# A change to a kernel

A Trainium2 kernel in raw Bass. Each change is traced through the code before it is run; then its result is given, and at the end why.

## The inputs

From the reference program:

~~~python
D_MODEL = 2048
BATCH = 1
SEQ = 256
DEPTH = 2
CHUNK = 64
QBLOCK = 128
N_A_LAYERS = DEPTH // 2
N_B_LAYERS = DEPTH - N_A_LAYERS
EXPAND = 2
W_A = EXPAND * D_MODEL
POOL_WINDOWS = (2, 4, 8, 16)
N_POOL_GROUPS = len(POOL_WINDOWS)
G_A = W_A // N_POOL_GROUPS
N_HEADS = 16
QK_NOPE = 128
QK_ROPE = 64
QK_HEAD = QK_NOPE + QK_ROPE
V_HEAD = 128
KV_LORA = 512
Q_LORA = 512
W_B = N_HEADS * V_HEAD
ROPE_THETA = 10000.0
EPS = 1e-6
DEPTH_2 = 1
HEAD_DIM = 64
A_HEADS = 16
A_KV_HEADS = 2
WINDOW = 128
BLOCK = 128
B_HEADS = 16
KV_RANK = 256
IDX_HEADS = 16
IDX_DIM = 64
TOPK_MAX = 256
NUM_BUCKETS = 32
MAX_DISTANCE = 128
D_FF = 5632
CONV_WIDTH = 3
NEG_INF = -1e30
IDX_SCALE = IDX_DIM ** -0.5 * IDX_HEADS ** -0.5
MIX_WIDTH = (A_HEADS + B_HEADS) * HEAD_DIM
A_Q = A_HEADS * HEAD_DIM
A_KV = A_KV_HEADS * HEAD_DIM
B_Q = B_HEADS * HEAD_DIM
I_Q = IDX_HEADS * IDX_DIM
IN_WIDTH = A_Q + 2 * A_KV + B_Q + KV_RANK + I_Q + IDX_DIM + IDX_HEADS
_drawn_inputs = setup_inputs
def setup_inputs(seed=0):
    out = dict(first_inputs(seed))
    for name, value in second_inputs(seed + 1).items():
        if name != "x":
            out[name + "_2"] = value
    return out
def setup_inputs(seed=0):
    import zlib
    import numpy as np
    out = dict(_drawn_inputs(seed))
    spreads = {}
    factors = {'a_norm_g': 3.294,
     'a_scale': 4.562,
     'kv_norm_g': 8.0,
     'kv_latent_g': 8.0,
     'k_norm_g': 8.0,
     'b_norm_g': 8.0,
     'b_q_latent_g': 8.0,
     'b_q_norm_g': 8.0,
     'norm_attn_2': 17.196,
     'attn_sinks_2': 64.0,
     'kv_norm_2': 64.0,
     'norm_ffn_2': 33.792,
     'conv_b_2': 62.104,
     'norm_final_2': 7.812,
     'b_mod_2': 3.54,
     'rel_bias_2': 8.0}
    for name, (base, spread) in spreads.items():
        noise = np.random.default_rng([zlib.crc32(name.encode()), seed]).standard_normal(out[name].shape)
        drawn = base * np.exp(spread * noise) if base else spread * noise
        out[name] = __import__('jax').numpy.asarray(drawn.astype(out[name].dtype))
    for name, factor in factors.items():
        out[name] = (out[name] * factor).astype(out[name].dtype)
    return out
~~~

## The kernel

This version passes the check below. Parts that the changes do not touch are left out, as marked.

~~~python
from contextlib import ExitStack
import numpy as np
import concourse.bass as bass
from concourse import mybir
F32 = mybir.dt.float32
F32R = mybir.dt.float32r
I32 = mybir.dt.int32
ALU = mybir.AluOpType
ACT = mybir.ActivationFunctionType
AX = mybir.AxisListType
P = 128
TOK = 256
HALVES = TOK // P
D = 2048
KD = D // P
# ... lines 16 to 22 left out
HEADS = 16
# ... lines 24 to 27 left out
HD = 64
TILES = HEADS * HD // P
# ... lines 30 to 34 left out
DFF = 5632
KF = DFF // P
FBLOCKS = DFF // 512
IDX_SCALE = HD ** -0.5 * HEADS ** -0.5
COL_QA, COL_KA, COL_VA, COL_QB, COL_C, COL_QI, COL_KW = 0, 1024, 1152, 1280, 2304, 2560, 3584
# ... lines 40 to 46 stand in the diff
SLAB_N = 512
SLAB = SLAB_K * SLAB_N
SC = P + TOK
V_A_NORM, V_A_SCALE, V_KV_NORM, V_KV_LAT, V_B_NORM, V_Q_LAT = 0, 16, 48, 64, 68, 84
V_NORM_ATTN, V_C, V_KV_NORM2, V_KN, V_QN, V_KR, V_QR, V_KRS, V_QRS = 88, 104, 120, 122, 123, 124, 125, 126, 127
V_BMOD, V_NORM_FFN, V_NORM_FIN, V_CONV, V_CONVB = 128, 224, 240, 256, 256 + 3 * KF
V_ROWS = V_CONVB + KF
# ... lines 54 to 58 left out
def constants():
    q = np.arange(P)[:, None]
    parts = {}
    parts["ident"] = np.eye(P)
# ... lines 63 to 88 left out
    cols, at = {}, 0
# ... lines 90 to 94 left out
LOW, MOD_AT, W_AT, MID, H_AT, FAR = 16512, 73824, 82048, 114816, 148288, 181056
MOD_RING = 3
MOD_RAW_AT = SB_END - MOD_RING * 4096
GROUP_AT = [0] + [40 + 56 * g for g in range(GROUPS)]
GATE_AT = [16, 72, 128, 168]
GATED_AT = [40, 96, 152, 192]
# ... lines 101 to 109 stand in the diff
        due = max(due, x + min(y - x, (n - a) * (y - x) // (b - a))) if n >= a else due
    return due
def pair_at(n):
    return PAIRS_AT + 8 * n
def is_query(k):
    return PAIRS_AT <= k < OUT_AT and (k - PAIRS_AT) % 8 in (2, 3)
def ff_at(i):
    return FF_AT + (16 + 24 * (i - 1) if i else 0)
class Count:
# ... lines 119 to 124 left out
    def total(self):
        return self.k
# ... lines 127 to 130 left out
def two_block_kernel(nc, t, out, cols):
    fixed = ExitStack()
    with fixed:
        def home(start, end):
            at = [start]
            def sb(name, shape, dt=F32):
                tile = nc.alloc_sbuf_tensor_at(name, shape, dt, offset=at[0])
                at[0] += -(-4 * int(np.prod(shape[1:])) // 32) * 32
                assert at[0] <= end, (name, at[0], end)
                return tile
            return sb
        def sem(name):
            return fixed.enter_context(nc.semaphore(name))
        low = home(LOW, MOD_AT)
        xT = low("xT", [P, KD, TOK])
# ... lines 146 to 148 left out
        vec = low("vec", [P, V_ROWS])
# ... lines 150 to 156 left out
        silu_c = low("silu_c", [P, KD])
# ... lines 158 to 165 left out
        x_inv = low("x_inv", [P, HALVES])
# ... lines 167 to 172 left out
        h_hi = h_sb("h_hi", [P, KD, TOK], F32R)
        h_lo = h_sb("h_lo", [P, KD, TOK], F32R)
# ... lines 175 to 181 left out
        side = fixed.enter_context(nc.psum_tensor("side", [P, 2, 512], F32))
# ... lines 183 to 190 left out
        rows = [mid(f"vec_rows{s}", [P, P]) for s in range(4)]
# ... lines 192 to 200 left out
        hk_hi = home(FAR, FAR + 16384)("hk_hi", [P, KD, TOK], F32R)
        hk_lo = home(MID, MID + 16384)("hk_lo", [P, KD, TOK], F32R)
        mid = home(MID, H_AT)
# ... lines 204 to 208 left out
        k_squares = home(MID + 16384, H_AT)
        k_sq = [k_squares(f"k_sq{m}", [P, 4, TOK]) for m in range(4)]
        mid = far = home(FAR, FAR + 16384)
# ... lines 212 to 225 left out
        vs = [far(f"vs{s}", [P, HALVES, 2 * VD]) for s in range(2)]
        angle = [a[:, :] for a in (sin, cos, rms_std, rms_inv)]
        far = home(FAR + 16384, MOD_RAW_AT - 1024)
# ... lines 229 to 231 left out
        q_lo = far("q_lo", [P, 4, TOK], F32R)
        m_kinv = far("m_kinv", [P, 2 * TOK])
        mid = home(MID, H_AT)
# ... lines 235 to 241 stand in the diff
        ki_dup = sin
        ka_dup = far("ka_dup", [P, 2, TOK])
        va_tok = rms_inv[:, :].rearrange("p (h d) -> p h d", h=HALVES)
        wi_tok = far("wi_tok", [P, HALVES, HEADS])
        probT = [far(f"probT{s}", [P, 2, SC]) for s in range(2)]
        idx, idx_work = probT[0][:, 0, :], probT[1][:, 0, :]
        top8 = far("top8", [P, HALVES, 8])
        quota = far("quota", [P, HALVES])
# ... lines 250 to 256 left out
        vb_tok = home(MOD_RAW_AT, SB_END)("vb_tok", [P, HALVES, HEADS * HD])
        mid, far = home(MID, H_AT), home(FAR, SB_END)
# ... lines 259 to 261 left out
        y_tok = [mid(f"y_tok{m}", [P, HALVES, 512]) for m in range(4)]
# ... lines 263 to 265 left out
        raw_landed = [sem(f"raw_landed{s}") for s in range(RING)]
        hi_ready = sem("hi_ready")
        lo_ready = sem("lo_ready")
        slab_used = sem("slab_used")
        acc_taken = [sem(f"acc_taken{s}") for s in range(2)]
        ident_in, table_in, vec_in, rel_in, pos_in, bias_in, bias_out, sinks_in = map(sem, (
# ... lines 272 to 278 stand in the diff
        x_ready = sem("x_ready")
        x_squared, x_meaned, x_diag, x_spread = map(sem, ("x_squared", "x_meaned", "x_diag", "x_spread"))
        sq_added = sem("sq_added")
        sq_ready, sq_summed, std_ready, norm_ready, h_hi_ready, h_lo_ready = map(sem, (
            "sq_ready", "sq_summed", "std_ready", "norm_ready", "h_hi_ready", "h_lo_ready"))
        pool_ready, pool_hi_ready, pool_lo_ready = map(sem, ("pool_ready", "pool_hi_ready", "pool_lo_ready"))
        y_hi_ready, y_lo_ready = map(sem, ("y_hi_ready", "y_lo_ready"))
        csilu_ready, mod_summed, mod_ready = map(sem, ("csilu_ready", "mod_summed", "mod_ready"))
        mod_landed = [sem(f"mod_landed{s}") for s in range(MOD_RING)]
        lat_sq, lat_stat, lat_std, lat_norm, lat_hi_ready, lat_lo_ready = map(sem, (
            "lat_sq", "lat_stat", "lat_std", "lat_norm", "lat_hi_ready", "lat_lo_ready"))
        angle_ready, trig_ready, kr_ready, kr_done = map(sem, ("angle_ready", "trig_ready", "kr_ready", "kr_done"))
        m_ksq, m_sq, m_swapped, m_folded, gate_in, gate_ready, m_stat, m_std, m_recip, m_diag_ready, m_spread, m_kinv_ready, m_qk, m_score, m_max_ready, m_exp, m_prob_ready, \
            m_turned, m_turned_in, m_pv, m_out_ready, m_mix_hi, mix_lo = map(sem, (
                "m_ksq", "m_sq", "m_swapped", "m_folded", "gate_in", "gate_ready", "m_stat", "m_std", "m_recip", "m_diag_ready", "m_spread", "m_kinv_ready", "m_qk", "m_score", "m_max_ready",
                "m_exp", "m_prob_ready", "m_turned", "m_turned_in", "m_pv", "m_out_ready", "m_mix_hi", "mix_lo"))
        side_done, side_taken = map(sem, ("side_done", "side_taken"))
        idx_dots, idx_relu, idx_added = map(sem, ("idx_dots", "idx_relu", "idx_added"))
        att = []
        for kind in ("win", "sel"):
            att.append({n: sem(f"{kind}_{n}") for n in (
                "score", "max", "exp", "inv", "prob", "turned", "turned_in", "pv", "mix_hi", "mix_lo")})
        conv_silu_ready, f_hi_ready, f_lo_ready = map(sem, ("conv_silu_ready", "f_hi_ready", "f_lo_ready"))
        fin_ready, fin_turned, fin_inv = map(sem, ("fin_ready", "fin_turned", "fin_inv"))
        y_copied = sem("y_copied")
        y_scaled = [sem(f"y_scaled{m}") for m in range(4)]
        y_stored = sem("y_stored")
        dve_step = sem("dve_step")
        mod_used = sem("mod_used")
# ... lines 308 to 319 left out
        def _(sp):
            slabs, mod_loads = Count(), Count()
# ... lines 322 to 330 left out
            def load(src, k, n):
                sp.wait_ge(lo_ready, slabs.value(1))
# ... lines 333 to 337 left out
            def load_heads(src):
                sp.wait_ge(lo_ready, slabs.value(1))
# ... lines 340 to 360 left out
            def bias_load(kind, h):
                if h == 0:
# ... lines 363 to 365 left out
                    else:
                        sp.wait_ge(att[0]["max"], TILES)
# ... lines 368 to 384 left out
            def late_vectors():
                taps = t["conv_w_2"][0].rearrange("w (r c) -> (w r) c", c=P)
                sp.dma_start(rows[1][0:96, :], t["b_mod_2"][0].rearrange("(r c) -> r c", c=P)).then_inc(vec_in, 16)
                sp.dma_start(rows[1][96:112, :], t["norm_ffn_2"][0].rearrange("(r c) -> r c", c=P)).then_inc(vec_in, 16)
                sp.dma_start(rows[1][112:128, :], t["norm_final_2"].rearrange("(r c) -> r c", c=P)).then_inc(vec_in, 16)
                sp.dma_start(rows[2][:, :], taps[0:P, :]).then_inc(vec_in, 16)
                sp.dma_start(rows[3][0:3 * KF - P, :], taps[P:3 * KF, :]).then_inc(vec_in, 16)
                sp.dma_start(rows[3][3 * KF - P:4 * KF - P, :], t["conv_b_2"][0].rearrange("(r c) -> r c", c=P)).then_inc(vec_in, 16)
# ... lines 393 to 456 left out
            for i in range(FBLOCKS // 2):
                for a in range(2):
                    ff_up(i * 2 + (a + 1))
# ... lines 460 to 466 stand in the diff
        @block.gpsimd
        def _(gp):
            for row, swapped, g in ((V_KR, V_KRS, t["k_norm_g"]), (V_QR, V_QRS, t["b_q_norm_g"][0])):
                for rep in range(2):
                    gp.dma_start(rows[0][row:row + 1, rep * ROPE:(rep + 1) * ROPE], g[NOPE:QK].unsqueeze(0)).then_inc(rope_rows_in, 16)
                    for half in range(2):
                        lo = rep * ROPE + half * (ROPE // 2)
                        frm = NOPE + (1 - half) * (ROPE // 2)
                        gp.dma_start(rows[0][swapped:swapped + 1, lo:lo + ROPE // 2],
                                     g[frm:frm + ROPE // 2].unsqueeze(0)).then_inc(rope_rows_in, 16)
# ... lines 477 to 485 left out
            def scale(kind):
                for p in range(TILES):
                    gp.wait_ge(att[kind]["inv"], p + 1)
                    pr, inv = prob[p % AHEAD], a_inv[p % AHEAD]
                    for half, (lo, hi) in enumerate(((0, P), (P, SC))):
# ... lines 491 to 493 left out
            scale(0)
            scale(1)
        @block.scalar
        def _(act):
            slabs, done, macros, groups, lats = (Count() for _ in range(5))
            def split(n):
                for _ in range(n):
                    s = slabs.slot(RING)
                    act.wait_ge(raw_landed[s], slabs.turn(RING, 1) * 16)
                    act.wait_ge(slab_used, slabs.value(1))
                    if is_query(slabs.total()):
                        for o, x in zip(query_parts(w_hi[s], True), query_parts(raw[s], False)):
                            last = act.activation(o, x, ACT.Copy)
                    else:
                        last = act.activation(w_hi[s][:, :], raw[s][:, :], ACT.Copy)
                    last.then_inc(hi_ready, 1)
                    slabs.step()
# ... lines 511 to 517 left out
                macros.step()
            vec_src = [
                (0, V_A_NORM, 16, t["a_norm_g"][0]), (0, V_A_SCALE, 32, t["a_scale"][0]), (0, V_KV_NORM, 16, t["kv_norm_g"]),
# ... lines 521 to 528 stand in the diff
            def square(m, o):
                act.activation(o[:, :, :], xT[:, 4 * m:4 * m + 4, :], ACT.Square).then_inc(sq_ready, 1)
            def square_added(m):
                by = macros.total() - 4 + m
# ... lines 533 to 536 left out
            def root():
                groups.step()
                act.wait_ge(sq_summed, groups.value())
                act.activation(rms_std[:, :], rms_sum, ACT.Sqrt, bias=eps[:, :], scale=1.0 / D).then_inc(std_ready, 1)
            norms = Count()
            def h_part(j, shift=None, hi=h_hi):
# ... lines 543 to 545 left out
                if shift is None:
                    last = act.activation(hi[:, 2 * j:2 * j + 2, :], x, ACT.Copy)
# ... lines 548 to 552 left out
            def h_split(shift=None):
                for j in range(KD // 2):
# ... lines 555 to 557 left out
            for m in range(4):
                act.wait_ge(x_in[m], 16)
                for half in range(HALVES):
                    o = flat(tmp[half][:, :, :]) if m < 2 else mod_acc[:, half * 1024:(half + 1) * 1024]
                    last = act.activation(o[:, m % 2 * 512:(m % 2 + 1) * 512], x_tok[:, half, m * 512:(m + 1) * 512],
                                          ACT.Square, accum_out=x_sq[:, half, m:m + 1])
                last.then_inc(x_squared, 1)
            split(1)
# ... lines 566 to 577 stand in the diff
            def pooled_hi(q):
                pools.step()
                act.wait_ge(pool_ready, pools.value())
                act.activation(pool_hi[:, 4 * q:4 * q + 4, :], tmp[q][:, :, :], ACT.Copy).then_inc(pool_hi_ready, 1)
            def gate_silu(q):
                s = product(8)
                taken(act.activation(gate_a[:, 4 * q:4 * q + 4, :], acc[s][:, :, :], ACT.Silu))
            def y_split(g, q):
# ... lines 586 to 589 left out
                act.activation(hi[:, 4 * q:4 * q + 4, :], tmp[q][:, :, :], ACT.Copy).then_inc(y_hi_ready, 1)
# ... lines 591 to 634 left out
            def latent_root(k):
                act.wait_ge(lat_stat, lats.value())
                act.activation(rms_std[:, :], lat_sum, ACT.Sqrt, bias=eps[:, :], scale=1.0 / (k * P)).then_inc(lat_std, 1)
            def latent_hi(a, hi, k):
                act.wait_ge(lat_norm, lats.value())
                act.activation(hi[:, :, :], a[:, 0:k, :], ACT.Copy).then_inc(lat_hi_ready, 1)
# ... lines 641 to 690 left out
            def m_roots():
                act.wait_ge(m_stat, pairs.value())
                act.activation(m_root[:, :], m_squares, ACT.Sqrt, bias=eps[:, :], scale=1.0 / QK).then_inc(m_std, 1)
# ... lines 694 to 698 left out
            def m_turn_in():
                act.wait_ge(m_turned, heads.value())
                act.activation(m_probT[:, :, :], sums[:, :, 0:SC], ACT.Copy).then_inc(m_turned_in, 1)
            def m_spread_in():
                act.wait_ge(m_spread, pairs.value())
                act.activation(m_kinv[:, :], sums[:, 1, :], ACT.Copy, scale=QK ** -0.5).then_inc(m_kinv_ready, 1)
            def m_silu(p):
                act.wait_ge(gate_in, p + 2)
                act.activation(gate_b[:, 2 * p:2 * p + 4, :], gate_b[:, 2 * p:2 * p + 4, :], ACT.Silu).then_inc(gate_ready, 1)
            def m_hi(p, n=1):
                act.wait_ge(m_out_ready, p + n)
                c = slice(2 * p, 2 * (p + n))
                act.activation(h_hi[:, c, :], gate_b[:, c, :], ACT.Copy).then_inc(m_mix_hi, 1)
# ... lines 712 to 748 left out
            split_to(OUT_AT + 7)
            m_spread_in()
            split_to(OUT_AT + 9)
            m_exps()
            split_to(OUT_AT + 11)
            m_turn_in()
            split_to(OUT_AT + 14)
            m_hi(PAIRS - 1)
            done.step(32)
# ... lines 758 to 765 stand in the diff
            def take_proj(m):
                s = product(8)
                taken(act.activation(proj[:, 4 * m:4 * m + 4, :], acc[s][:, :, :], ACT.Copy))
            def attention_step(kind, q, at):
                sm = att[kind]
                if 0 <= q - 2:
                    p = q - 2
                    act.wait_ge(sm["pv"], p + 1)
                    o = h_hi[:, p + TILES, :] if kind else proj[:, p, :]
                    act.activation(o, sums[:, 0, 0:TOK], ACT.Copy).then_inc(sm["mix_hi"], 1)
                split_to(at + 4)
                if 0 <= q - 1 < TILES:
                    p = q - 1
                    act.wait_ge(sm["turned"], p + 1)
                    act.activation(probT[p % 2][:, :, :], sums[:, :, 0:SC], ACT.Copy).then_inc(sm["turned_in"], 1)
                if q < TILES:
                    pr, a = prob[q % AHEAD], q % AHEAD
                    act.wait_ge(sm["max"], q + 1)
                    for half, (lo, hi) in enumerate(((0, P), (P, SC))):
# ... lines 785 to 793 left out
            split_to(WIN_AT + 3)
            for q in range(TILES + 2):
                at = WIN_AT + 2 * q
# ... lines 797 to 801 left out
                if q == 7:
                    s = product(2)
                    taken(act.activation(kiwi[:, :], acc[s][0:KW, 0, :], ACT.Copy))
                if q <= TILES:
                    split_to(at + 5)
            for p in range(TILES):
                split_to(DOTS_AT + 3 + p)
# ... lines 809 to 811 left out
                act.activation(prob[p % AHEAD][:, :, :], side[:, :, 0:SC], ACT.Relu).then_inc(idx_relu, 1)
                if p == 3:
                    take_proj(4)
                    act.wait_ge(acc_taken[(macros.total() - 1) % 2], (macros.total() - 1) // 2 + 2)
                    act.activation(tmp[0][:, 0:2, :], proj[:, T_C:T_C + 2, :], ACT.Square).then_inc(lat_sq, 1)
# ... lines 817 to 820 left out
            split_to(MIX_AT)
            take_proj(3)
            act.wait_ge(att[0]["mix_hi"], TILES)
            for u in range(2):
                act.activation(h_hi[:, 4 * u:4 * u + 4, :], proj[:, 4 * u:4 * u + 4, :], ACT.Copy).then_inc(win_split, 1)
            for o in ([kb[:, 4 * n:4 * n + 4, :] for n in range(2)], [vb_tok[:, n, :] for n in range(2)]):
                done.step(2)
                act.wait_ge(slab_used, done.value(RING))
                for n in range(2):
                    s = macros.slot(2)
                    x = acc[s][:, :, :] if len(o[n].shape) == 3 else flat(acc[s][:, :, :])
                    taken(act.activation(o[n], x, ACT.Copy))
# ... lines 833 to 835 left out
            split_to(SEL_AT + 3)
            for q in range(TILES + 2):
                attention_step(1, q, SEL_AT + 2 * q)
                if q <= TILES:
                    split_to(SEL_AT + 2 * q + 5)
            done.step(16)
# ... lines 842 to 849 stand in the diff
            def ff_u():
                act.wait_ge(acc_taken[macros.slot(2)], macros.turn(2, 2))
                macros.step()
                act.activation(conv_silu[:, :, :], conv[:, :, :], ACT.Silu).then_inc(conv_silu_ready, 1)
            def ff_g(a):
                act.wait_ge(acc_taken[macros.slot(2)], macros.turn(2, 2))
                macros.step()
                act.activation(f_hi[a][:, :, :], f_raw[:, :, :], ACT.Copy).then_inc(f_hi_ready, 1)
            for i in range(FBLOCKS):
# ... lines 859 to 864 left out
            split_to(FF_AT + 24 * FBLOCKS)
# ... lines 866 to 870 left out
            act.activation(y_tok[0][:, :, :], side[:, :, :], ACT.Copy).then_inc(y_copied, 1)
            square_added(3)
            act.wait_ge(fin_turned, 2)
            act.activation(y_tok[1][:, :, :], side[:, :, :], ACT.Copy).then_inc(y_copied, 1)
            groups.step()
            act.wait_ge(sq_summed, groups.value())
            act.activation(x_ms[:, :], sums[:, 0, 0:HALVES], ACT.Sqrt, bias=eps[:, :], scale=1.0 / D).then_inc(std_ready, 1)
            act.wait_ge(fin_turned, 3)
            act.wait_ge(fin_inv, 1)
# ... lines 880 to 885 stand in the diff
            dve.sem_inc(lo_ready, RING)
            for s in acc_taken:
                dve.sem_inc(s, 1)
            for s in (mod_ready, m_qk):
# ... lines 890 to 895 left out
            def mod_tiles():
                while mod_at.total() < mod_due(slabs.total()):
                    n, j = mod_at.total(), mod_at.slot(MOD_TILES)
                    x, o = mod_raw[n % MOD_RING], mod_acc[:, j % 2 * 1024:(j % 2 + 1) * 1024]
                    dve.wait_ge(mod_landed[n % MOD_RING], mod_at.turn(MOD_RING, 1) * 16)
                    if j < 2:
                        if n:
                            dve.wait_ge(mod_summed, n // MOD_TILES)
                        ins = dve.tensor_scalar(o, x[:, :], silu_c[:, 0:1], None, ALU.mult)
                    else:
                        dve.wait_ge(mod_used, n - 1)
                        ins = dve.scalar_tensor_tensor(o, x[:, :], silu_c[:, j // 2:j // 2 + 1], o, ALU.mult, ALU.add)
                    ins.then_inc(mod_used, 1)
                    mod_at.step()
            def split(n):
                for _ in range(n):
                    s = slabs.slot(RING)
                    dve.wait_ge(hi_ready, slabs.value(1))
                    if is_query(slabs.total()):
# ... lines 915 to 919 left out
                    slabs.step()
# ... lines 921 to 942 left out
                last = dve.tensor_scalar(rms_std[:, half * P:(half + 1) * P], tab("ident"), x_inv[:, half:half + 1], None, ALU.mult)
# ... lines 944 to 948 left out
            def norm_parts(first, gain, shift=None, inv=rms_inv[:, :], hi=h_hi, lo=h_lo):
# ... lines 950 to 972 left out
            def norm(first, gain, shift=None, inv=rms_inv[:, :]):
# ... lines 974 to 976 left out
                for j in range(KD // 2):
                    low(j)
                    if j + 2 < KD // 2:
                        scaled(j + 2)
            sq_adds, squares = Count(), Count()
            def add_squares(m):
                if m >= 2:
                    dve.wait_ge(sq_added, sq_adds.value())
                dve.wait_ge(sq_ready, squares.value(m + 1))
# ... lines 986 to 992 stand in the diff
            scaled, low = norm_parts(0, lambda c: col(V_A_NORM + c), inv=rms_sum)
            scaled(0)
            scaled(1)
            for j in range(KD // 2):
                low(j)
                split(1)
# ... lines 999 to 1004 stand in the diff
                    taken(dve.tensor_tensor(xT[:, bass.ds(m, 4), :], acc[s][:, :, :], xT[:, bass.ds(m, 4), :], ALU.add))
                else:
                    for n in range(4):
                        x = flat(xT[:, bass.ds(m + n, 1), :])
                        last = dve.scalar_tensor_tensor(x, acc[s][:, n, :], mod[:, scale, bass.ds(m + n, 1)], x, ALU.mult, ALU.add)
                    taken(last)
            mods = Count()
            def take_mod(v):
                mods.step()
                dve.wait_ge(mod_summed, mods.value())
                m = flat(mod[:, bass.ds(v, 1), :])
                dve.tensor_tensor(m, mod_cols, vec[:, bass.ds(v * KD + V_BMOD, KD)], ALU.add).then_inc(mod_ready, 1)
            dve.wait_ge(table_in, 16)
            dve.wait_ge(csilu_ready, 1)
            pools, ys = Count(), Count()
            def split_to(n):
                split(n - slabs.total())
# ... lines 1022 to 1168 left out
            dve.tensor_copy(lines[:, :], side[0:2 * HEADS, 1, 0:SC]).then_inc(line_ready, 1)
# ... lines 1170 to 1172 left out
            def take_gates(p):
# ... lines 1174 to 1176 left out
                dve.wait_ge(acc_taken[(macros.total() - 1) % 2], (macros.total() - 1) // 2 + 2)
# ... lines 1178 to 1227 left out
            def m_low(p, n=1):
# ... lines 1229 to 1231 left out
                dve.tensor_tensor(h_lo[:, c, :], gate_b[:, c, :], f32(h_hi[:, c, :]), ALU.subtract).then_inc(mix_lo, 1)
            for n in range(PAIRS):
# ... lines 1234 to 1257 left out
                if n == 5:
                    take_mod(3)
            split_to(OUT_AT + 7)
            m_low(PAIRS - 2)
            split_to(OUT_AT + 8)
            m_soft()
            split_to(OUT_AT + 10)
            m_scale()
            split_to(OUT_AT + 14)
# ... lines 1267 to 1278 stand in the diff
            dve.wait_ge(mod_ready, 6)
            dve.scalar_tensor_tensor(gain2[:, :], mod[:, 4, :], 1.0, col(V_NORM_FFN, KD), ALU.add, ALU.mult)
            done.step(58 + 4)
            macros.step(8 + 4)
            dve.wait_ge(sinks_in, 16)
            def softmax(kind, p):
# ... lines 1285 to 1290 left out
                dve.scalar_tensor_tensor(pr[:, :, 0:P], side[:, :, 0:P], HD ** -0.5, bias[:, heads, P:TOK], ALU.mult, ALU.add)
                link(dve.scalar_tensor_tensor(pr[:, :, P:SC], side[:, :, P:SC], HD ** -0.5, bias[:, heads, :], ALU.mult, ALU.add))
# ... lines 1293 to 1306 left out
            def mix_low(kind, p):
                sm = att[kind]
                dve.wait_ge(sm["mix_hi"], p + 1)
                c = p + TILES
                dve.tensor_tensor(h_lo[:, c, :], sums[:, 0, 0:TOK], f32(h_hi[:, c, :]), ALU.subtract).then_inc(sm["mix_lo"], 1)
            def windows_low(u):
                dve.wait_ge(win_split, u + 1)
                c = slice(4 * u, 4 * u + 4)
                dve.tensor_tensor(h_lo[:, c, :], proj[:, c, :], f32(h_hi[:, c, :]), ALU.subtract).then_inc(att[0]["mix_lo"], 1)
# ... lines 1316 to 1325 left out
            dve.tensor_copy(flat(ka_dup[:, :, :]), side[:, 0, :])
            dve.tensor_copy(flat(va_tok), side[:, 1, 0:TOK]).then_inc(side_taken, 1)
            split_to(WIN_AT + 3)
            dve.wait_ge(bias_in, 16 * HEADS)
            for q in range(TILES + 2):
                attention_step(0, q, WIN_AT + 2 * q)
                if q == TILES:
                    dve.wait_ge(side_done, 2)
                    dve.tensor_copy(ki_dup[:, :], side[:, 1, 0:TOK])
                    wi = side[:, 0, 0:2 * P].rearrange("p (h n) -> p h n", h=2)
                    dve.tensor_scalar(wi_tok[:, :, :], wi[:, :, HD:KW], IDX_SCALE, None, ALU.mult).then_inc(side_taken, 1)
                if q <= TILES:
                    split_to(WIN_AT + 2 * q + 5)
# ... lines 1339 to 1341 left out
            for p in range(TILES):
                dve.wait_ge(idx_relu, p + 1)
# ... lines 1344 to 1351 left out
                split_to(DOTS_AT + 4 + p)
                if p == 5:
                    latent_scale(tmp[1], 2, V_KV_NORM2, src=lambda n: proj[:, T_C + n, :], inv=cos)
            latent_low(tmp[1], 2, lat_hi, lat_lo)
            link(dve.tensor_copy(idx_work[:, :], idx[:, :]))
            for r in range(TOPK // 8):
                for half, c in halves:
                    last = dve.max(top8[:, half, :], idx_work[:, c])
                link(last)
                if r < TOPK // 8 - 1:
                    for half, c in halves:
# ... lines 1363 to 1370 stand in the diff
            for half, c in halves:
                thr = top8[:, half, 7:8]
                dve.tensor_scalar(idx_work[:, c], idx[:, c], thr, None, ALU.is_gt)
# ... lines 1374 to 1385 left out
            split_to(SEL_AT + 3)
            dve.wait_ge(bias_in, 16 * 2 * HEADS)
            for q in range(TILES + 2):
                attention_step(1, q, SEL_AT + 2 * q)
                if q % 2 == 0 and q < TILES:
                    add_product(4, 2 * q, scale=2)
# ... lines 1392 to 1405 stand in the diff
                s = product(8)
                def tap(w, n):
                    return col(V_CONV + w * KF + i * 4 + n)
# ... lines 1409 to 1424 left out
            for i in range(FBLOCKS):
# ... lines 1426 to 1429 left out
                split_to(ff_at(i) + 21)
                ff_low(i % 2)
                if i:
# ... lines 1433 to 1441 stand in the diff
                    last = dve.tensor_scalar(x_gained[m][:, n, :], xT[:, 4 * m + n, :], col(V_NORM_FIN + 4 * m + n), None, ALU.mult)
                last.then_inc(fin_ready, 1)
                if m in (1, 2):
                    add_squares(m)
            norms.step()
# ... lines 1447 to 1457 stand in the diff
            last.then_inc(y_scaled[3], 1)
        @block.tensor
        def _(pe):
            slabs, macros, groups, h_groups, lats = (Count() for _ in range(5))
            pe.sem_inc(slab_used, RING)
            pe.sem_inc(m_pv, 2)
            ident = tab("ident")
            def mm(o, lhsT, rhs, start=False, stop=False):
                return pe.matmul(o, lhsT, rhs, start=start, stop=stop, skip_group_check=True)
            def w_slot(k, n):
                s = slabs.slot(RING)
                hi = w_hi[s][:, 0:k * n].rearrange("p (k n) -> p k n", k=k)
                lo = w_lo[s][:, 0:k * n].rearrange("p (k n) -> p k n", k=k)
                pe.wait_ge(lo_ready, slabs.value(RING + 1))
# ... lines 1472 to 1477 left out
            def gemm(n_slabs, x_hi, x_lo, tiles, k=SLAB_K, n=SLAB_N, before=None, x0=0, between=None, a=None, parts=None):
                if a is None:
                    a = acc[set_free()]
                for s in parts or range(n_slabs):
                    w = slabs.slot(RING)
                    hi = w_hi[w][:, 0:k * n].rearrange("p (k n) -> p k n", k=k)
                    lo = w_lo[w][:, 0:k * n].rearrange("p (k n) -> p k n", k=k)
                    if before:
                        before(s)
                    pe.wait_ge(hi_ready, slabs.value(1))
                    for i, (c0, rows) in enumerate(tiles):
                        for kk in range(k):
                            x = s * k + kk + x0
                            first = s == 0 and kk == 0 and i % 2 == 0
                            mm(a[0:rows, i, :], hi[:, kk, c0:c0 + rows], x_hi[:, x, :], start=first)
                            mm(a[0:rows, i, :], hi[:, kk, c0:c0 + rows], x_lo[:, x, :])
                        if between:
                            between(s)
                    pe.wait_ge(lo_ready, slabs.value(RING + 1))
                    for i, (c0, rows) in enumerate(tiles):
                        for kk in range(k):
                            x = s * k + kk + x0
                            end = s == n_slabs - 1 and kk == k - 1 and (i % 2 == 1 or i == len(tiles) - 1)
                            last = mm(a[0:rows, i, :], lo[:, kk, c0:c0 + rows], x_hi[:, x, :], stop=end)
                    last.then_inc(slab_used, 1)
                    slabs.step()
                return a
            four = [(i * P, P) for i in range(4)]
# ... lines 1506 to 1518 left out
            def h_ready(base):
                def before(s):
                    pe.wait_ge(h_lo_ready, base + s + 1)
                return before
            pe.wait_ge(ident_in, 16)
            for m in range(4):
# ... lines 1525 to 1527 left out
                for n in range(4):
                    for half in range(HALVES):
# ... lines 1530 to 1543 stand in the diff
                pe.wait_ge(mod_used, mods.value() * MOD_TILES)
                if mods.total() > 1:
                    pe.wait_ge(mod_ready, mods.value())
                for n in range(KD):
                    last = mm(mod_cols[:, n:n + 1], mod_acc[:, n * P:(n + 1) * P], ones[:, 0:1], start=n == 0, stop=n == KD - 1)
                last.then_inc(mod_summed, 1)
            def mod_columns(per=1, guard=None):
                mods.step()
                at = Count()
                def between(s):
                    for _ in range(per):
                        n = at.total()
                        if n == KD:
                            return
                        if n == 0:
                            pe.wait_ge(mod_used, mods.value() * MOD_TILES)
                            pe.wait_ge(mod_ready, mods.value())
                            if guard:
                                guard()
                        last = mm(mod_cols[:, n:n + 1], mod_acc[:, n * P:(n + 1) * P], ones[:, 0:1], start=n == 0, stop=n == KD - 1)
                        if n == KD - 1:
                            last.then_inc(mod_summed, 1)
                        at.step()
                return between
# ... lines 1568 to 1574 left out
            def pool_out(g, sums_at=None):
                hi, lo = y_two[g == 2]
                for m in range(4):
                    gemm(4, hi, lo, four, before=gated, between=mod_columns() if m == sums_at else None)
                ys.step(2)
# ... lines 1580 to 1585 stand in the diff
                    gemm(8, h_hi, h_lo, four)
                for m in range(2):
                    gemm(4, pool_hi, pool_lo, four, before=pooled)
# ... lines 1589 to 1591 left out
            gemm(8, hk_hi, hk_lo, four, before=h_ready(8))
            norm_sums([k_sq[0]], 3)
            gemm(1, hk_hi, hk_lo, [(0, ROPE)], k=KD, n=ROPE)
# ... lines 1595 to 1602 left out
            gemm(8, h_hi, h_lo, four, before=query_latent)
            pe.wait_ge(rel_in, 32)
            pe.wait_ge(table_in, 16)
            mm(side[0:2 * HEADS, 1, 0:SC], rel[0:CAUSAL_ROW + 1, :], tab("onehot", rows=CAUSAL_ROW + 1), start=True, stop=True).then_inc(line_sum, 1)
            def gates(before=None, between=None):
                gemm(4, h_hi, h_lo, four[0:2], k=4, n=256, before=before, between=between)
            gates(before=lambda s: s == 2 and latent_sum(kq[1], 4))
# ... lines 1610 to 1683 left out
            def stages(n):
                def before(s):
# ... lines 1686 to 1734 left out
            def scores(kind, p):
# ... lines 1736 to 1738 left out
                tile_scores(side, q, k).then_inc(att[kind]["score"], 1)
# ... lines 1740 to 1764 left out
            def dup_keys():
                by = macros.total() - 2
                pe.wait_ge(acc_taken[by % 2], by // 2 + 2)
                pe.wait_ge(mod_ready, 6)
                for n in range(2):
                    mm(side[:, 0, n * TOK:(n + 1) * TOK], tab(f"dup{n}"), proj[:, T_KA, :], start=n == 0, stop=n == 1)
                for half in range(HALVES):
                    tok = slice(half * P, (half + 1) * P)
                    last = pe.transpose(side[:, 1, tok], proj[:, T_VA, tok], ident)
                last.then_inc(side_done, 1)
            def index_keys():
                by = macros.total() - 2
                pe.wait_ge(acc_taken[by % 2], by // 2 + 2)
                pe.wait_ge(att[0]["max"], TILES)
                mm(side[:, 1, 0:TOK], tab("dup0", rows=HD), kiwi[0:HD, :], start=True, stop=True)
                for half in range(HALVES):
                    tok = slice(half * P, (half + 1) * P)
                    last = pe.transpose(side[:, 0, half * P:half * P + KW], kiwi[:, tok], ident[0:KW, 0:KW])
                last.then_inc(side_done, 1)
            def index_dots(p):
                if p == 0:
                    pe.wait_ge(side_taken, 2)
                else:
                    pe.wait_ge(idx_relu, p)
                tile_scores(side, proj[:, T_QI + p, :], ki_dup).then_inc(idx_dots, 1)
            def mixing(s):
                k = slabs.total()
                if k == DUP_AT:
                    dup_keys()
                if k == WIN_AT:
                    pe.wait_ge(side_taken, 1)
                    pe.wait_ge(std_ready, 3)
                if 0 <= k - WIN_AT < 2 * TILES + 3:
                    attention_step(0, k - WIN_AT)
                if k == KEYS_AT:
                    index_keys()
                if 0 <= k - DOTS_AT < TILES:
                    index_dots(k - DOTS_AT)
# ... lines 1803 to 1825 stand in the diff
                hi, lo = w_slot(1, SLAB)
                for i in range(TILES):
                    if r == 0 and i == 4:
# ... lines 1829 to 1835 left out
                slabs.step()
            sets = [set_free()]
            for r in range(2):
                hi, lo = w_slot(1, SLAB)
                for half in range(HALVES):
# ... lines 1841 to 1850 left out
                slabs.step()
            def windowed(s):
                mixing(s)
                pe.wait_ge(att[0]["mix_lo"], s // 2 + 1)
            for m in range(4):
                gemm(4, h_hi, h_lo, four, before=windowed)
            def selected(s):
                mixing(s)
                pe.wait_ge(att[1]["mix_lo"], 2 * s + 2)
            a0 = gemm(4, h_hi, h_lo, four, x0=TILES, before=selected, parts=(0, 1))
            a1 = gemm(4, h_hi, h_lo, four, x0=TILES, before=selected, parts=(0, 1))
            for part in (2, 3):
                for a in (a0, a1):
                    gemm(4, h_hi, h_lo, four, x0=TILES, before=selected, a=a, parts=(part,))
# ... lines 1865 to 1870 stand in the diff
                    gemm(8, h_hi, h_lo, four, before=before)
            def ff_down(a):
                ffs.step()
                pe.wait_ge(f_lo_ready, ffs.value())
                for m in range(4):
                    gemm(2, f_hi[a], f_lo[a], four)
            ff_up(h_ready(32))
            for i in range(FBLOCKS // 2):
# ... lines 1879 to 1881 left out
            def turn_out(m, o):
                pe.wait_ge(fin_ready, m + 1)
                for half in range(HALVES):
                    for n in range(4):
                        last = pe.transpose(o[:, half, n * P:(n + 1) * P], x_gained[m][:, n, half * P:(half + 1) * P], ident)
                last.then_inc(fin_turned, 1)
            def token_squares(b, first, end):
                for n in range(4):
                    for half in range(HALVES):
# ... lines 1891 to 1895 left out
            for m in range(4):
                gemm(2, f_hi[0], f_lo[0], four)
                if m == 2:
                    turn_out(0, side)
            pe.wait_ge(y_copied, 1)
            turn_out(1, side)
# ... lines 1902 to 1906 left out
            turn_out(3, acc_banks[(macros.total() + 1) % 2])
# ... lines 1908 to 1924 left out
~~~

## The check

Each version is built for the chip and then run in the instruction-level simulator with its race detector on. The run must end, and the outputs must be finite and agree with the reference within bounds. A version can fail by a data race, a semaphore race, a deadlock, NaN or inf, wrong values, a read of memory that it has not written, or a refusal by the build. The simulator fills memory that was never written with NaN and refuses most reads of bytes that still belong to an earlier tile. The race detector takes semaphore waits and drains, with what follows from them, as order. Queue order serves between TensorE's matmuls and transposes, except in the row-tile case below; on another engine it does not order a compute instruction's write after an earlier compute instruction's read, whatever the distance. It also counts as data races, when nothing orders them, two engines on one PSUM bank and 32-partition quadrant, reads included; two matmuls from different row tiles of one tiling mode into one bank and quadrant; and two Pool instructions in which different Q7 cores both read or both write the same 16 partitions, the cores being counted from each operand's start partition. A wait on an engine's compute instruction covers its earlier compute instructions. Most reads of SBUF or PSUM bytes last written under another tensor's name are refused, padding included.

## Change 1, to the kernel above

~~~diff
--- before.py
+++ after.py
@@ -40,7 +40,7 @@
 KW = HD + HEADS
 T_KA, T_VA, T_QB, T_C, T_QI = COL_KA // P, COL_VA // P, COL_QB // P, COL_C // P, COL_QI // P
 PROJ = COL_KW // P
-N_VEC = 17
+N_FIRST, N_LATE = 11, 6
 RING = 4
 AHEAD = 3
 SLAB_K = 2
@@ -101,9 +101,9 @@
 MOD_TILES = 2 * KD
 KV_AT, GATES_AT, PAIRS_AT, OUT_AT, IN2_AT, MIX_AT, FF_AT = 224, 241, 245, 305, 337, 399, 431
 LINES_AT, BIAS_STORE_AT, BIAS_LOAD_AT, BIAS_NEXT_AT = 250, 257, 327, 390
-DUP_AT, WIN_AT, KEYS_AT, DOTS_AT, LAT_AT, MOD_COLS_AT, SEL_AT = 363, 365, 382, 384, 389, 393, 403
+DUP_AT, WIN_AT, KEYS_AT, DOTS_AT, LAT_AT, SEL_AT = 363, 365, 382, 384, 389, 403
 MOD_PACE = ((16, 0), (62, 32), (74, 32), (122, 64), (134, 64), (188, 96), (202, 96), (214, 104), (241, 104), (285, 128),
-            (294, 128), (314, 148), (324, 148), (336, 160), (341, 160), (361, 179), (384, 192))
+            (294, 128), (314, 148), (324, 148), (336, 160), (341, 160), (363, 176), (385, 186), (396, 192))
 def mod_due(n):
     due = 0
     for (a, x), (b, y) in zip(MOD_PACE, MOD_PACE[1:]):
@@ -235,7 +235,7 @@
         proj = mid("proj", [P, PROJ, TOK])
         lat_hi = mid("lat_hi", [P, 2, TOK], F32R)
         lat_lo = mid("lat_lo", [P, 2, TOK], F32R)
-        kb = home(MOD_AT, W_AT)("kb", [P, TILES, TOK])
+        kb = proj[:, T_QI:T_QI + TILES, :]
         far = home(FAR, MOD_RAW_AT)
         bias = far("bias", [P, HEADS, TOK])
         kiwi = far("kiwi", [KW, TOK])
@@ -272,7 +272,7 @@
             "ident_in", "table_in", "vec_in", "rel_in", "pos_in", "bias_in", "bias_out", "sinks_in"))
         lines_out = sem("lines_out")
         win_split = sem("win_split")
-        rope_rows_in = sem("rope_rows_in")
+        rope_rows_in, first_in = sem("rope_rows_in"), sem("first_in")
         x_in = [sem(f"x_in{m}") for m in range(4)]
         const_set, x_turned, vec_turned, vec_ready, line_sum, line_ready = map(sem, (
             "const_set", "x_turned", "vec_turned", "vec_ready", "line_sum", "line_ready"))
@@ -460,7 +460,7 @@
                     ff_down(i * 2 + a)
             ff_down(FBLOCKS - 1)
             out_v = out[0].rearrange("(h p) d -> p h d", p=P)
-            for m in range(4):
+            for m in (0, 2, 3, 1):
                 sp.wait_ge(y_scaled[m], 1)
                 sp.dma_start(out_v[:, :, m * 512:(m + 1) * 512], y_tok[m][:, :, :]).then_inc(y_stored, 16)
             sp.wait_ge(y_stored, 64)
@@ -521,8 +521,9 @@
                 (0, V_KV_LAT, 4, t["kv_latent_g"]), (0, V_B_NORM, 16, t["b_norm_g"][0]), (0, V_Q_LAT, 4, t["b_q_latent_g"][0]),
                 (0, V_NORM_ATTN, 16, t["norm_attn_2"][0]), (0, V_C, 16, t["c_2"][0]), (0, V_KV_NORM2, 2, t["kv_norm_2"][0]),
                 (0, V_KN, 1, t["k_norm_g"][0:NOPE]), (0, V_QN, 1, t["b_q_norm_g"][0, 0:NOPE])]
+            assert len(vec_src) == N_FIRST
             for r, at, n, v in vec_src:
-                act.dma_start(rows[r][at:at + n, :], v.rearrange("(r c) -> r c", c=P)).then_inc(vec_in, 16)
+                act.dma_start(rows[r][at:at + n, :], v.rearrange("(r c) -> r c", c=P)).then_inc(first_in, 16)
             def sqrt_table():
                 act.activation(warm[:, :], eps[:, :], ACT.Sqrt)
             sq_adds = Count()
@@ -566,12 +567,12 @@
             act.wait_ge(x_meaned, 1)
             act.activation(x_ms[:, :], x_ms[:, :], ACT.Sqrt, bias=eps[:, :], scale=1.0 / D).then_inc(std_ready, 1)
             split(RING - 1)
-            act.wait_ge(vec_ready, 1)
-            act.activation(silu_c[:, :], vec[:, V_C:V_C + KD], ACT.Silu).then_inc(csilu_ready, 1)
             for j in range(KD // 2):
                 h_part(j)
                 if j >= 3:
                     split(1)
+            act.wait_ge(vec_ready, 1)
+            act.activation(silu_c[:, :], vec[:, V_C:V_C + KD], ACT.Silu).then_inc(csilu_ready, 1)
             pools = Count()
             def split_to(n):
                 split(n - slabs.total())
@@ -758,8 +759,9 @@
             macros.step(4)
             sqrt_table()
             for m in range(4):
-                split_to(OUT_AT + (20, 21, 29, 36)[m])
+                split_to(OUT_AT + (20, 21, 29, 33)[m])
                 square_added(m)
+            split_to(OUT_AT + 36)
             sq_adds.step(2)
             root()
             h_split(0)
@@ -842,8 +844,9 @@
             macros.step(4)
             sqrt_table()
             for m in range(4):
-                split_to(MIX_AT + (28, 29, 33, 36)[m])
+                split_to(MIX_AT + (28, 29, 33, 34)[m])
                 square_added(m)
+            split_to(MIX_AT + 36)
             sq_adds.step(2)
             root()
             h_split(3)
@@ -880,6 +883,10 @@
             for half in range(HALVES):
                 last = act.activation(y_tok[2][:, half, :], acc_banks[macros.slot(2)][:, half, :], ACT.Copy, scale=x_inv[:, half:half + 1])
             last.then_inc(y_scaled[2], 1)
+            act.wait_ge(y_copied, 2)
+            for half in range(HALVES):
+                last = act.activation(y_tok[1][:, half, :], y_tok[1][:, half, :], ACT.Copy, scale=x_inv[:, half:half + 1])
+            last.then_inc(y_scaled[1], 1)
         @block.vector
         def _(dve):
             slabs, done, macros, norms, lats, steps = (Count() for _ in range(6))
@@ -986,7 +993,7 @@
                 sq_adds.step()
                 dve.tensor_tensor(tmp[0][:, :, :], tmp[0][:, :, :], tmp[1][:, :, :], ALU.add).then_inc(sq_added, 1)
             dve.wait_ge(vec_turned, 1)
-            dve.tensor_copy(vec[:, :], side[:, 0, 0:V_ROWS]).then_inc(vec_ready, 1)
+            dve.tensor_copy(vec[:, 0:P], side[:, 0, 0:P]).then_inc(vec_ready, 1)
             norms.step()
             dve.wait_ge(vec_ready, 1)
             dve.wait_ge(x_spread, 1)
@@ -999,6 +1006,8 @@
                 if j + 2 < KD // 2:
                     scaled(j + 2)
             link(dve.memset(csum[:, :, 0:PAD], 0.0))
+            dve.wait_ge(vec_turned, 2)
+            dve.tensor_copy(vec[:, P:V_ROWS], side[:, 1, 0:V_ROWS - P]).then_inc(vec_ready, 1)
             def add_product(n_slabs, m, scale=None):
                 s = product(n_slabs)
                 if scale is None:
@@ -1267,12 +1276,13 @@
             m_gate(PAIRS - 1)
             m_low(PAIRS - 1)
             for m in range(4):
-                split_to(OUT_AT + (19, 20, 28, 36)[m])
+                split_to(OUT_AT + (19, 20, 28, 33)[m])
                 add_product((15, 1, 8, 8)[m], 4 * m)
                 if m in (1, 2):
                     split(2)
                     add_squares(m)
             squares.step(4)
+            split_to(OUT_AT + 36)
             norm_root()
             norm(24, lambda c: gain1[:, c:c + 1], shift=0)
             take_mod(4)
@@ -1363,8 +1373,6 @@
                         last = dve.match_replace(idx_work[:, c], top8[:, half, :], idx_work[:, c], -3e38)
                     link(last)
                 split(1)
-                if r == 1:
-                    take_mod(5)
                 if r in (3, 4):
                     windows_low(r - 3)
             cum, equal = prob[0][:, 0, :], prob[0][:, 1, :]
@@ -1392,14 +1400,17 @@
                 if q <= TILES:
                     split_to(SEL_AT + 2 * q + 5)
             for m in range(4):
-                split_to(MIX_AT + (27, 28, 32, 36)[m])
+                split_to(MIX_AT + (27, 28, 32, 33)[m])
                 add_product((7, 1, 4, 4)[m], 4 * m, scale=2)
                 if m in (1, 2):
                     split(2)
                     add_squares(m)
             squares.step(4)
+            split_to(MIX_AT + 36)
             norm_root()
             norm(32, lambda c: gain2[:, c:c + 1], shift=3)
+            take_mod(5)
+            dve.wait_ge(mod_ready, 7)
             ffs = Count()
             def ff_conv(i):
                 ffs.step()
@@ -1433,9 +1444,9 @@
                     for m in range(4):
                         split_to(ff_at(i) + 22 + 2 * m)
                         add_product(2, 4 * m, scale=5)
-            split_to(FF_AT + 24 * FBLOCKS)
             dve.wait_ge(f_lo_ready, FBLOCKS)
             for m in range(4):
+                split_to(FF_AT + 24 * FBLOCKS - (2, 0, 0, 0)[m])
                 add_product(2, 4 * m, scale=5)
                 added()
                 for n in range(4):
@@ -1447,11 +1458,10 @@
             dve.wait_ge(std_ready, norms.value())
             dve.reciprocal(x_inv[:, :], x_ms[:, :]).then_inc(fin_inv, 1)
             dve.wait_ge(fin_inv, 1)
-            for m in range(2):
-                dve.wait_ge(y_copied, m + 1)
-                for half in range(HALVES):
-                    last = dve.tensor_scalar(y_tok[m][:, half, :], y_tok[m][:, half, :], x_inv[:, half:half + 1], None, ALU.mult)
-                last.then_inc(y_scaled[m], 1)
+            dve.wait_ge(y_copied, 1)
+            for half in range(HALVES):
+                last = dve.tensor_scalar(y_tok[0][:, half, :], y_tok[0][:, half, :], x_inv[:, half:half + 1], None, ALU.mult)
+            last.then_inc(y_scaled[0], 1)
             dve.wait_ge(fin_turned, 4)
             for half in range(HALVES):
                 last = dve.tensor_scalar(y_tok[3][:, half, :], acc_banks[(macros.total() + 1) % 2][:, half, :], x_inv[:, half:half + 1], None, ALU.mult)
@@ -1530,14 +1540,18 @@
                         c = (4 * m + n) * P
                         last = pe.transpose(acc[m % 2][:, n, half * P:(half + 1) * P], x_tok[:, half, c:c + P], ident)
                 last.then_inc(x_turned, 1)
-            pe.wait_ge(vec_in, 16 * N_VEC)
+            pe.wait_ge(first_in, 16 * N_FIRST)
             pe.wait_ge(rope_rows_in, 16 * 12)
-            for r, n in enumerate((P, P, P, V_ROWS - 3 * P)):
-                last = pe.transpose(side[:, 0, r * P:r * P + n], rows[r][0:n, :], ident[0:n, 0:n])
-            last.then_inc(vec_turned, 1)
+            pe.transpose(side[:, 0, 0:P], rows[0][:, :], ident).then_inc(vec_turned, 1)
             pe.wait_ge(const_set, 1)
             pe.wait_ge(x_diag, 1)
             mm(rms_sum, ones[:, 0:P], rms_std[:, :], start=True, stop=True).then_inc(x_spread, 1)
+            def late_vectors():
+                pe.wait_ge(vec_in, 16 * N_LATE)
+                pe.wait_ge(vec_ready, 1)
+                for r, n in ((1, P), (2, P), (3, V_ROWS - 3 * P)):
+                    last = pe.transpose(side[:, 1, (r - 1) * P:(r - 1) * P + n], rows[r][0:n, :], ident[0:n, 0:n])
+                last.then_inc(vec_turned, 1)
             mods = Count()
             def mod_sum():
                 mods.step()
@@ -1580,6 +1594,8 @@
             for g in range(GROUPS):
                 for m in range(2):
                     gemm(8, h_hi, h_lo, four, before=h_ready(0))
+                    if g == 0 and m == 0:
+                        late_vectors()
                 if 0 < g < GROUPS - 1:
                     pool_out(g - 1, sums_at=2)
                 for m in range(2):
@@ -1803,23 +1819,17 @@
                 if k == LAT_AT:
                     latent_sum(tmp[0], 2)
                 if k == SEL_AT:
-                    pe.wait_ge(mod_ready, 7)
+                    pe.wait_ge(idx_relu, TILES)
                     pe.wait_ge(lat_std, 3)
                 if 0 <= k - SEL_AT < 2 * TILES + 3:
                     attention_step(1, k - SEL_AT)
-            def index_read():
-                pe.wait_ge(idx_relu, TILES)
-            columns = mod_columns(4, index_read)
-            def columns_at(s):
-                if slabs.total() == MOD_COLS_AT:
-                    columns(s)
             for m in range(3):
                 gemm(8, h_hi, h_lo, four, before=h_ready(24))
             for m in range(2):
                 gemm(8, h_hi, h_lo, four, before=mixing)
             gemm(2, h_hi, h_lo, [(0, KW)], k=8, n=KW, before=mixing)
-            gemm(8, h_hi, h_lo, four, before=mixing)
-            gemm(8, h_hi, h_lo, four, before=mixing, between=columns_at)
+            for m in range(2):
+                gemm(8, h_hi, h_lo, four, before=mixing)
             pe.wait_ge(lat_lo_ready, 3)
             sets = [set_free()]
             for r in range(2):
@@ -1865,6 +1875,7 @@
             for m in range(2, 4):
                 gemm(4, h_hi, h_lo, four, x0=TILES)
             norm_sums(tmp, 2)
+            mod_sum()
             ffs = Count()
             def ff_up(before=None):
                 for m in range(2):
~~~

### Trace

1. Hunks in order.
- `N_VEC = 17` becomes `N_FIRST, N_LATE = 11, 6`.
- `MOD_COLS_AT` is removed; `MOD_PACE` reaches 192 at slab 396 instead of 384.
- `kb` moves from `MOD_AT` into `proj[:, T_QI:T_QI + TILES, :]`.
- New semaphore `first_in`; SP stores in order (0, 2, 3, 1).
- ACT's 11 vector DMAs increment `first_in`; the `silu_c` activation moves after the `h_part` loop.
- ACT split points: `OUT_AT + 33`, then 36; `MIX_AT + 34`, then 36. ACT now scales `y_tok[1]`.
- DVE copies `vec[:, 0:P]` early and `vec[:, P:V_ROWS]` from `side[:, 1]` later; split points change; `take_mod(5)` moves after `norm(32, ...)`; the tail split moves into the loop; DVE no longer scales `y_tok[1]`.
- PE: one early transpose, new `late_vectors()` after the first gemm, `mod_ready >= 7` replaced by `idx_relu >= TILES`, `columns_at` removed, `mod_sum()` after `norm_sums(tmp, 2)`.

2. DMA counts. `vec_src` lists 3 + 3 + 3 + 2 = 11 entries, so the assert holds and `first_in` ends at 176. SP's `late_vectors` issues 6 DMAs, so `vec_in` ends at 96. Both waits take the full count. `rows[0]` rows 0..123 come from `vec_src`, rows 124..127 from the GpSimd DMAs under `rope_rows_in >= 192`.

3. Late transposes. `V_ROWS = 256 + 132 + 44 = 432`. They write `side[:, 1, 0:128]`, `128:256`, `256:304`; DVE copies `0:V_ROWS - P` = 0:304. Bank 1 is written after `vec_ready >= 1`. DVE reads it after `vec_turned >= 2`. Can PE and DVE wait on each other? The first gemm needs `h_lo_ready` 1..8 and slabs 0..7; DVE's `low(j)` and `split(1)` loop supplies these before `dve.wait_ge(vec_turned, 2)`. ACT's `vec_ready >= 1` follows an early DVE copy, and `csilu_ready` is awaited later by DVE; `mod_due` is 0 below slab 16. Every first-group column (`V_C`, `V_A_NORM`) is under 128. `V_BMOD` = 128 is first read in `take_mod`, many semaphores later. Where `rms_sum` and `mod_cols` lie in PSUM is left out.

4. `kb` in `proj`. `T_QI = 2560 / 128 = 20`, so `kb` is tiles 20..27 of 28 (`PROJ = 3584 / 128`), under the name `proj`. Earlier reader: `tile_scores(side, proj[:, T_QI + p, :], ki_dup).then_inc(idx_dots, 1)`. ACT writes `kb` after its Relu loop, whose waits are left out, and after `act.wait_ge(slab_used, done.value(RING))` on a slab beyond `MIX_AT - 4`; the dots were issued at slabs 384..391, and a wait on a later PE instruction covers them. `take_proj(3)` writes tiles 12..15, apart from `kb`.

5. Why `kb` moved: `mod_acc` stays live to `mod_sum()`. Does `mod_raw` now collide with `vb_tok = home(MOD_RAW_AT, SB_END)`? `mod_due(n)`: n = 385 gives 186, n = 390 gives 186 + 5·6//11 = 188, n = 396 gives 192. DVE reads the last `mod_raw` tile in the split that reaches about 396. ACT writes `vb_tok` after `slab_used` of the value slabs. `MIX_AT = 399` lies four slabs before `SEL_AT = 403`; with `IN2_AT = 337` plus 58 slabs = 395, the key slabs are 395, 396 and the value slabs 397, 398. PE's `w_slot` for slab 398 waits `lo_ready >= 398 + 5`, DVE's split of slab 398, which follows its reads at 396 and carries `mod_used` order only through the later increment covering earlier instructions. The write is therefore ordered.

6. Mod column 5. DVE's initial increment of `mod_ready` is 1, `take_mod(0..4)` bring 6, `take_mod(5)` brings 7. PE's `mod_sum()` is step 6: `mod_used >= 192`, `mod_ready >= 6`, both reachable. `mod_summed` reaches 6, DVE takes it after `norm(32, ...)`, then `dve.wait_ge(mod_ready, 7)` orders the `scale=5` reads. PE issues `mod_sum()` before `ff_up(h_ready(32))`, so no cycle. The old `take_mod(5)` came after `mod_ready >= 6` uses in `dup_keys`, which stay unchanged.

7. Does `mod_sum()` share a bank with a live reader? The removed `index_read` guard and the `mod_ready >= 6` in `dup_keys` point to `mod_cols` living in `side`, though the definition is left out. The last reader of `side` in the selected attention is DVE's `softmax`; PE's `selected` waits `att[1]["mix_lo"] >= 8`, a later DVE instruction. The next PE write of `side` is `turn_out(0, side)` behind `fin_ready`, after `take_mod(5)`. ACT's `root()` reads `rms_sum`; the first norm uses `inv=rms_sum` while `side[:, 0]` holds `vec`, which fits `sums` rather than `side`, but this is unprinted. At `SEL_AT`, the first score into `side` now waits `idx_relu >= 8`, the last ACT read of it; the wait that the removed `index_read` guard gave is thus kept.

8. Split points at `OUT_AT`. The four gemms cover slabs 305..336. DVE's m = 3 now splits to 338 before `add_product`, which needs slab 336: split of slab 337 needs `hi_ready`, which ACT gives after `slab_used >= 338` (initial 4 plus slabs 0..333). ACT splits to 338 before `square_added(3)`, then 341, needing slab 336 used. For m = 2, DVE goes to 333 plus `split(2)` = 335, below 338, so no negative count matters. DVE's `split_to(341)` needs ACT past `square_added(3)`, which needs DVE's `add_product` m = 3, already issued. No cycle. The mod pace there (160 at 336..341) is unchanged.

9. Split points at `MIX_AT`. Gemms end at slab 430. DVE m = 2: split to 431, `add_product`, `split(2)` to 433; m = 3 asks 432, an empty range. DVE's `add_squares(2)` needs ACT's `square_added(2)`, after ACT's split to 432; DVE's split of slab 432 needs ACT's split to 433, issued after `square_added(2)`, which needs DVE's `add_product` m = 2, issued before. Slab 432 needs slab 428 used; PE needs only `lo_ready` up to 430. The chain resolves.

10. Tail. `FF_AT + 24·11 = 695` slabs. DVE m = 0 splits to 693 and then takes the product of slabs 687, 688; PE needs nothing beyond that split. `dve.wait_ge(f_lo_ready, FBLOCKS)` now precedes the split but waits on DVE's own `ff_low`. m = 1 completes to 695. ACT had split to 695, needing slab 690 used, whose accumulator is the other set.

11. `y_tok[1]` on ACT. Its write is `...then_inc(y_copied, 1)`, the second increment; `act.wait_ge(y_copied, 2)` orders the same-engine read, which the Trainium skill page "PSUM — Partial Sum Buffer" supports: an increment on the engine instruction fires at completion. `x_inv` is covered by `act.wait_ge(fin_inv, 1)`. In-place Copy with a pointer scale has the form of an SBUF activation, legal on ScalarE. SP waits `y_scaled[1] >= 1`; `y_stored` totals 64.

12. Weighing. No printed line yields a race, cycle or unwritten read. The riskiest accesses are the `vb_tok` write after the delayed `mod_raw` reads, closed through `pe.wait_ge(lo_ready, slabs.value(RING + 1))` and `act.wait_ge(slab_used, ...)`, and `mod_sum()` beside `root()`, whose banks are unprinted. The forecast is a pass.

Verdict before the run: it passes the check (chance of passing: 66 in 100).

### Result

The version passed the check. It also gave the right result on a Trainium2 chip.

## Why change 1 passed

A near version deadlocked:

~~~text
DeadlockException: Deadlock detected!
simulate(): machine quiescent with 38 timeline(s) still parked — deadlock:
  Core 0: ACT waits for DVE, DVE waits for ACT.
  Core 0: ACT is stuck at I-4116 (EventSemaphore, just before kernel.py:531): acc_taken0 (Sem107) is 46 and must be >= 47. DVE I-7736 (TensorScalarPtr, kernel.py:1018) would add 1, but comes 6 instructions after I-7728, where DV
~~~

From that version to this one:

~~~diff
--- before.py
+++ after.py
@@ -845,5 +845,5 @@
             sqrt_table()
             for m in range(4):
-                split_to(MIX_AT + (28, 29, 33, 33)[m])
+                split_to(MIX_AT + (28, 29, 33, 34)[m])
                 square_added(m)
             split_to(MIX_AT + 36)
~~~

The tightest place is the split pacing at `MIX_AT`. DVE's m = 2 trip runs `split_to(MIX_AT + 32)` = 431, `add_product`, then `split(2)`, so it splits slabs 431 and 432. Slab 432 needs `hi_ready >= 433`, by `dve.wait_ge(hi_ready, slabs.value(1))`. DVE reaches the m = 3 `add_product`, whose `taken(last)` raises `acc_taken`, only after that. The rule comes from the code: before `square_added(3)`, ACT must have split every slab DVE splits before its m = 3 product. `split_to(MIX_AT + (28, 29, 33, 34)[m])` gives 432 at m = 2 and 433 at m = 3, just enough.

The near version has 33 at m = 3, so ACT stops at 432 and enters `square_added(3)`. Its message shows ACT at I-4116 with acc_taken0 at 46, needing 47, and DVE I-7736 (TensorScalarPtr, kernel.py:1018, the `scalar_tensor_tensor` of `add_product`) six instructions behind I-7728. The message is cut there; the one changed line only moves ACT's split of slab 432 ahead of `square_added(3)`, so what DVE lacked was `hi_ready` for slab 432. A cycle of semaphore waits would hang a chip as well (not run). At `OUT_AT`, DVE and ACT both split to 338 at m = 3, so 33 suffices. The passing version also gave the right result on the chip.

The trace in hindsight. The forecast was right. Step 9 decided it: DVE's slab 432 needs ACT's split to 433, issued before `square_added(3)`; the near version's deadlock is that dependency unmet. Step 5's slab numbers (395 to 398) recount correctly, but steps 3, 4 and 7 rested on left-out lines: the places of `rms_sum` and `mod_cols`, the waits of the Relu loop, and a guess that `mod_cols` lies in `side`. Steps 8 and 9 took the wait inside `square_added` without its printed body; the message shows it is on `acc_taken`. The pass settles, for the checker, the doubts on `mod_sum()` beside `root()` and on `vb_tok` over `mod_raw`.

To carry over. When split points of a shared slab ring move on two engines, count the consumer's real position, including extra `split(2)` calls that overshoot its next `split_to`, and check that the producer has split at least that far before it waits on the consumer's next product.
